# A change to a kernel

A Trainium2 kernel in raw Bass. Each change is traced through the code before it is run; then its result is given, and at the end why.

## The inputs

From the reference program:

~~~python
D_MODEL = 1024
BATCH = 1
SEQ = 256
DEPTH = 2
GRID_W = 64
CTX_LEN = 256
EPS = 1e-6
ROPE_BASE = 10000.0
QBLK = 128
HEAD_DIM = 64
SWA_HEADS = 4
SWA_KV_HEADS = 2
WINDOW = 128
DIFF_HEADS = 4
DIFF_QK_DIM = 32
DIFF_V_DIM = 64
MLA_HEADS = 4
MLA_Q_RANK = 192
MLA_KV_RANK = 128
MLA_NOPE = 64
MLA_ROPE = 32
MLA_V = 64
GDN_HEADS = 4
GDN_DK = 64
GDN_DV = 64
GDN_CONV = 5
GDN_CHUNK = 64
GDN_QKV = 2 * GDN_HEADS * GDN_DK + GDN_HEADS * GDN_DV
N_EXPERTS = 64
N_GROUPS = 8
TOPK_GROUPS = 4
TOP_K = 6
EXPERT_FF = 256
SHARED_FF = 256
ROUTED_SCALE = 2.5
MOE_BLOCK = 128
IN_SPLITS = (
    SWA_HEADS * HEAD_DIM,
    SWA_KV_HEADS * HEAD_DIM,
    SWA_KV_HEADS * HEAD_DIM,
    DIFF_HEADS * 2 * DIFF_QK_DIM,
    DIFF_HEADS * 2 * DIFF_QK_DIM,
    DIFF_HEADS * DIFF_V_DIM,
    MLA_Q_RANK,
    MLA_KV_RANK,
    MLA_ROPE,
    GDN_QKV,
    GDN_HEADS * GDN_DV,
    GDN_HEADS,
    GDN_HEADS,
    GDN_HEADS,
    GDN_HEADS,
)
IN_WIDTH = sum(IN_SPLITS)
~~~

The reference program's inputs, by name, type and shape:

~~~text
x: float32 [1, 256, 1024]
c: float32 [1, 1024]
ctx: float32 [1, 256, 1024]
c_ctx: float32 [1024]
w_ada: float32 [2, 1024, 6144]
b_ada: float32 [2, 6144]
norm1_g: float32 [2, 1024]
norm2_g: float32 [2, 1024]
w_in: float32 [2, 1024, 2672]
w_out: float32 [2, 1024, 1024]
swa_sinks: float32 [2, 4]
diff_lq1: float32 [2, 32]
diff_lk1: float32 [2, 32]
diff_lq2: float32 [2, 32]
diff_lk2: float32 [2, 32]
diff_norm_g: float32 [2, 64]
mla_q_norm_g: float32 [2, 192]
mla_kv_norm_g: float32 [2, 128]
mla_w_uq: float32 [2, 192, 384]
mla_w_ukv: float32 [2, 128, 512]
gdn_conv_w: float32 [2, 5, 768]
gdn_a_log_f: float32 [2, 4]
gdn_a_log_b: float32 [2, 4]
gdn_dt_bias_f: float32 [2, 4]
gdn_dt_bias_b: float32 [2, 4]
gdn_norm_g: float32 [2, 64]
moe_w_router: float32 [2, 1024, 64]
moe_bias: float32 [2, 64]
moe_w_gate: float32 [2, 64, 1024, 256]
moe_w_up: float32 [2, 64, 1024, 256]
moe_w_down: float32 [2, 64, 256, 1024]
shared_w_gate: float32 [2, 1024, 256]
shared_w_up: float32 [2, 1024, 256]
shared_w_down: float32 [2, 256, 1024]
final_norm_g: float32 [1024]
~~~

## The kernel

This version passes the check below. Parts that the changes do not touch are left out, as marked.

~~~python
from contextlib import ExitStack
import math
import numpy as np
import concourse.bass as bass
from concourse import mybir
from concourse.alu_op_type import AluOpType as ALU
ACT = mybir.ActivationFunctionType
AX = mybir.AxisListType
F32 = mybir.dt.float32
I32 = mybir.dt.int32
P = 128
D, KD = 1024, 1024 // P
SEQ = 256
T, NT, NLAT = 512, 4, 2
DEPTH = 2
IN_W = 2672
EPS = 1e-6
NE, TOPK, NG, TOPG = 64, 6, 8, 4
FF = 256
RING = 3
SLOT = KD * 768
# ... lines 22 to 38 left out
SLOTS = 4
def loads_of(l):
    first, n = [], 0
    for unit in moe_units(l):
# ... lines 43 to 96 left out
class Steps:
    def __init__(self, nc, ctx, known):
        self.nc, self.ctx, self.known, self.seen, self.count, self.sems = nc, ctx, known, {}, {}, {}
    def sem(self, name):
        if name not in self.sems:
            self.sems[name] = self.ctx.enter_context(self.nc.semaphore(name))
        return self.sems[name]
# ... lines 104 to 107 left out
    def done(self, engine, step, layer, *at, by=1):
        name = self.name(engine, step, layer)
        self.count[name] = self.count.get(name, 0) + by
        key = (engine, step, layer, *at)
        assert key not in self.seen, key
        self.seen[key] = self.count[name]
        return self.sem(name), by
    def after(self, engine, step, layer, *at):
# ... lines 116 to 126 stand in the diff
        done, after = st.done, st.after
        def sb(name, n, parts=P, dt=F32):
            return ctx.enter_context(nc.sbuf_tensor(name, [parts, n], dt))
# ... lines 130 to 132 left out
        ring = sb('ring', RING * SLOT)
        x_t = sb('x_t', KD * T)
        h_t = sb('h_t', KD * T)
        rows = [sb(f'rows{l}', P) for l in range(DEPTH)]
        cols = [sb(f'cols{l}', 118) for l in range(DEPTH)]
        BCW = 192 + 128 + 64 + 64 + 4 + 64 + 128 + 16
        bc = [sb(f'bc{l}', BCW) for l in range(DEPTH)]
        mod = [sb(f'mod{l}', 96) for l in range(DEPTH)]
        amp = [sb(f'amp{l}', 32) for l in range(DEPTH)]
# ... lines 142 to 146 left out
        bank = [ctx.enter_context(nc.psum_tensor(f'bank{b}', [P, 512], F32)) for b in range(8)]
        def C(name):
            return cst[:, CO[name][0]:CO[name][1]]
        def area(at, *dims, parts=P, dt=None):
            n = int(np.prod(dims))
            assert at + n <= ARENA, (at, n)
            v = arena[0:parts, at:at + n]
            if dt is not None:
                v = v.bitcast(dt)
            if len(dims) == 2:
                v = v.rearrange("p (a b) -> p a b", b=dims[1])
            if len(dims) == 3:
                v = v.rearrange("p (a b c) -> p a b c", b=dims[1], c=dims[2])
            return v, at + n
        ident, ones = C('ident'), C('ones')
        xT = x_t[:].rearrange("p (c t) -> p c t", t=T)
        hT = h_t[:].rearrange("p (c t) -> p c t", t=T)
        Y = h_t[:].rearrange("p (i n) -> p i n", n=D)
        SC = cond[:].rearrange("p (k m) -> p k m", m=32)
        lamt = small[:, 16:24]
        GNS = small[:, 64:80]
        NEXP = small[:, 80:88]
        DZ, at = area(0, NT, 272)
        GP, at_gdn = area(at, 6, 520)
        x_rows, _ = area(at_gdn, NT, D)
        AV, at = area(at_gdn, NT, 128)
        BV, at = area(at, NT, 256)
        QMT, at_pa = area(at, 4, T, parts=96)
        CC, _ = area(at, NT, 352)
        rstd_s, n_at = area(at, T)
        rstd_t, n_at = area(n_at, T)
        PA, at_pb = area(at_pa, NT, 384)
        QM, _ = area(at_pa, NT, 384)
        PX, _ = area(at_pa, 3, 512)
        PB, at_qa = area(at_pb, NT, 512)
        KMT, _ = area(at_pb, 4, T, parts=96)
        DD, _ = area(at_pb, NT, 8, 64)
        QAT, at = area(at_qa, 2, T)
        KAT, at = area(at, T)
# ... lines 186 to 198 stand in the diff
        PXT, _ = area(at_kf, 3, 512)
        SM, at = area(at, 512)
        NEGM, at = area(at, NT, 16)
        SUMS, at = area(at, NT, 16)
        RINV, at = area(at, NT, 16)
        ESINK, at = area(at, NT, 4)
        SST, at = area(at, NT, 4)
        GT, _ = area(NT * 272, NT, 768)
        CV = ring[:, 2 * SLOT:2 * SLOT + 6 * T].rearrange("p (c t) -> p c t", t=T)
        at = at_gdn + 6 * T
        GQ, at = area(at, NT, 512, parts=64)
        GK, at = area(at, NT, 512, parts=64)
        GA, at = area(at, NT, 8)
        GG, at = area(at, NT, 8)
        GB, at = area(at, NT, 8)
        GC, at = area(at, NT, 8)
        GN, at = area(at, NT, 8)
        GW, at_w = area(at, NT * 8)
        QSQ, _ = area(at_w, NT * 8, 64)
        GSQ, _ = area(at_w, NT * 4, 64)
# ... lines 219 to 232 left out
        YT, _ = area(at_gdn, KD, T)
        rstd2_s, at = area(0, T)
        rstd2_t, at = area(at, T)
        LG, at = area(at, NT, 64)
        CH, at = area(at, NT, 64)
        TOP8, at = area(at, NT * 8, 8)
        GSC, at = area(at, NT, 8)
        GT8, at = area(at, NT, 8)
        GIX, at = area(at, NT, 8, dt=I32)
        GIF, at = area(at, NT, 8)
        GMK, at = area(at, NT, 8)
        OHG, at = area(at, NT * 4, 8)
        E8, at = area(at, NT, 8)
        EIX, at = area(at, NT, 8, dt=I32)
        EIF, at = area(at, NT, 8)
        OH, at = area(at, NT * 6, 64)
        OH2, at = area(at, NT * 6, 64)
        WK, at = area(at, NT, 6)
        WS, at = area(at, NT)
        VC, at = area(at, NT, 64)
        VT, at = (arena[0:NE, at:at + T], at + T)
        LST, at = (arena[0:NE, at:at + T], at + T)
        LEFT, at = area(at, 1)
        COLS = NE * (T // CAP + 1)
        KEYS, at = area(at, NE, parts=NE)
        PERM, at = area(at, NE, parts=NE)
        RANKC, at = area(at, 8, parts=NE)
        MASK, at = area(at, NT, NE)
        EID, at = area(at, NE, parts=1, dt=I32)
        CODI, at = (arena[:, at:at + COLS].bitcast(I32), at + COLS)
        TOKI, at = (arena[:, at:at + COLS].bitcast(I32), at + COLS)
        cix, at = (arena[:, at:at + 3].bitcast(I32), at + 3)
        tix, at = (arena[:, at:at + 3].bitcast(I32), at + 3)
        at_sh = at
        HR, _ = area(at, NT // 2, D)
        xg, at = area(at, 3, D)
        SH1, _ = area(at, 2, T)
        SH2, _ = area(at + 2 * T, 2, T)
        xgT, at = area(at, 2, D)
        sg, at = area(at, 2, FF)
        hh, at = area(at, 2, FF)
        hhT, at = area(at, 2, FF)
        extra_at = ARENA - SLOT
        assert at <= extra_at, (at, extra_at)
# ... lines 277 to 299 stand in the diff
            return NLAT if latent(l) else NT
        WIN = [(0, 768, None), (768, 1536, None), (1536, 1632, (2400, 2672)), (1632, 2400, None)]
# ... lines 302 to 326 left out
        def m_sem(l, name):
            return st.sem(f'{name}_{l}')
# ... lines 329 to 333 left out
        def in_slot(l, r):
            return len(range(r, len(moe_units(l)), RING))
# ... lines 336 to 348 stand in the diff
                    for k0, k1 in ((0, 3), (3, 6), (6, 8)):
                        put(dst[:, k0:k1], src[:, k0:k1])
                if kind == 'ada':
                    by_rows(kview(v, 768), io['w_ada'][l].rearrange("(k p) n -> p k n", p=P)[:, :, 768 * j:768 * j + 768])
                if kind == 'in':
                    src = io['w_in'][l].rearrange("(k p) n -> p k n", p=P)
                    a, b, more = WIN[j]
                    if more:
                        dst = kview(v[:, 0:KD * 368], 368)
                        put(dst[:, :, 0:b - a], src[:, :, a:b])
                        for k in (0, 4):
                            put(dst[:, k:k + 4, b - a:368], src[:, k:k + 4, more[0]:more[1]])
                    else:
                        by_rows(kview(v, 768), src[:, :, a:b])
                if kind == 'mla':
                    for q in range(2):
                        put(v[0:96, 384 * q:384 * q + 384], io['mla_w_uq'][l, 96 * q:96 * q + 96, :])
                    put(v[:, 768:1280], io['mla_w_ukv'][l])
                if kind == 'out':
                    by_rows(kview(v[:, 0:KD * 512], 512), io['w_out'][l].rearrange("(k p) n -> p k n", p=P)[:, :, 512 * j:512 * j + 512])
                if kind == 'router':
                    by_rows(kview(v[:, 0:KD * NE], NE), io['moe_w_router'][l].rearrange("(k p) n -> p k n", p=P))
                if kind == 'shared':
                    gu, dn = expert_views(v)
# ... lines 373 to 383 stand in the diff
                gu, dn = expert_views(expert_slot(l, n))
                w = [io[k][l, e] if isinstance(e, int) else io[k][l, bass.ds(e, 1)].rearrange("o a b -> (o a) b")
                     for k in ('moe_w_gate', 'moe_w_up', 'moe_w_down')]
                sp.dma_start(gu[:, 0], w[0].rearrange("(p k) n -> p k n", k=KD)).then_inc(gu_sem, 16)
                sp.dma_start(gu[:, 1], w[1].rearrange("(p k) n -> p k n", k=KD)).then_inc(gu_sem, 16)
                sp.dma_start(dn, w[2].rearrange("(p k) n -> p k n", k=2)).then_inc(dn_sem, 16)
            def load_unit(l, u):
                unit, n0 = moe_units(l)[u], loads_of(l)[u]
                rows = [io[k][l] for k in ('moe_w_gate', 'moe_w_up', 'moe_w_down')]
                at_e = []
                for m, r in enumerate(unit):
# ... lines 395 to 397 left out
                    else:
                        e = sp.value_load(EID[0:1, r:r + 1], min_val=0, max_val=NE - 1)
                        at_e.append([w[bass.ds(e, 1)].rearrange("o a b -> (o a) b") for w in rows])
                    gu, _ = expert_views(expert_slot(l, n))
# ... lines 402 to 408 stand in the diff
                        sp.dma_start(gu[:, g], at_e[m][g].rearrange("(p k) n -> p k n", k=KD)).then_inc(st.sem(f'gu{n % SLOTS}_loaded'), 16)
                for m, r in enumerate(unit):
                    n = n0 + m
                    _, dn = expert_views(expert_slot(l, n))
                    if n >= SLOTS:
# ... lines 414 to 419 stand in the diff
                r8 = lambda v: v.rearrange("(k p) -> k p", p=P)
                row(0, 48, r8(io['b_ada'][l]))
                row(48, 8, r8(io['norm1_g'][l]))
                row(56, 8, r8(io['norm2_g'][l]))
                row(64, 8, r8(io['final_norm_g']))
                row(72, 8, r8(io['c'][0]))
# ... lines 426 to 436 stand in the diff
                             'diff_lq1', 'diff_lq2', 'diff_lk1', 'diff_lk2',
                             'gdn_a_log_f', 'gdn_a_log_b', 'gdn_dt_bias_f', 'gdn_dt_bias_b'):
                    src = io[name][l:l + 1, :]
                    n = src.shape[1]
                    sp.dma_start(bc[l][:, q:q + n], io[name][l].partition_broadcast(P)
                                 ).then_inc(*done('DMA', 'bc.all', l, name, by=16))
# ... lines 443 to 452 stand in the diff
                    load_unit(l, u)
                n_units, rounds = len(moe_units(l)), len(more_starts(l))
                sp.wait_ge(*after('DVE', 'rt.flag', l))
                with sp.If(sp.value_load(flags[0:1, l:l + 1], min_val=0, max_val=NE * CODES) > 0):
                    with sp.Fori(0, NE) as e:
                        sp.wait_ge(m_sem(l, 'down_done'), rounds * e + n_units)
                        load_expert(l, e, 0, m_sem(l, 'more_loaded'), m_sem(l, 'more_loaded'))
                    sp.wait_ge(m_sem(l, 'down_done'), NE * rounds + n_units)
# ... lines 461 to 518 left out
        TR = ([(lambda i, h=h: PA[:, i, P * h:P * h + P], QAT[:, h], P, 64 ** -0.5)
# ... lines 520 to 525 left out
        TM = ([(lambda i, h=h: QM[:, i, 96 * h:96 * h + 96], QMT[:, h], 96, 96 ** -0.5) for h in range(4)]
# ... lines 527 to 548 left out
        def _(pe):
            def mm(o, a, b, first=True, last=True):
                return pe.matmul(o, a, b, start=first, stop=last)
            def tr(o, a):
                return pe.transpose(o, a, ident[0:a.shape[0], 0:a.shape[0]])
            def wait(*step):
                pe.wait_ge(*after(*step))
            def squares_sum(l, norm, n):
                for c in range(KD):
# ... lines 558 to 572 stand in the diff
            for l in range(DEPTH):
                n_tok = P * tiles(l)
                if l == 0:
# ... lines 576 to 618 stand in the diff
                    n = scan_tokens(l, m)
# ... lines 620 to 630 stand in the diff
                    if k == 7:
# ... lines 632 to 634 left out
                    if k >= 8:
                        wait(evac_engine(k - 8), 'tr.out', l, k - 8)
# ... lines 637 to 644 stand in the diff
                    if v == 0:
                        wait('ACT', 'tr.out', l, 8)
                        wait('DVE', 'tr.out', l, 7)
# ... lines 648 to 650 left out
                    else:
                        if v == 4:
                            wait('DVE', 'tr.out', l, 9)
# ... lines 654 to 669 left out
                for step in range(U + 2):
                    u = step
                    if u < U:
                        i, m = divmod(u, 16)
                        q, k, _ = attention_map(i, m)
# ... lines 675 to 697 left out
                wait('DVE', 'att.y', l, tiles(l) - 1, 1)
# ... lines 699 to 768 left out
                wait('DVE', 'gdn.end', l)
                wait('DVE', 'dif.gain', l)
                for c in range(KD):
                    if c >= 4:
                        wait(evac_engine(c), 'yt.out', l, c - 4)
                    for i in range(tiles(l)):
                        last = tr(bank[c % 4][:, P * i:P * i + P], Y[:, i, P * c:P * c + P])
                    last.then_inc(*done('PE', 'yt.unit', l, c))
# ... lines 777 to 785 stand in the diff
                        last = mm(bank[4 + m % 4][:, 0:n_tok], w[:, k, P * (m % 4):P * (m % 4) + P], YT[:, k, 0:n_tok], k == 0, k == KD - 1)
                    last.then_inc(*done('PE', 'out.unit', l, m))
# ... lines 788 to 795 stand in the diff
                    last.then_inc(*done('PE', 'rt.logits', l, i))
                for i in range(tiles(l)):
                    for half in range(2):
                        if i >= 1:
                            wait('DVE' if half == 0 else 'ACT', 'rt.rows', l, i - 1, half)
# ... lines 801 to 809 stand in the diff
                        for k in range(KD):
                            last = mm(bank[4 + 2 * f + g][:, 0:n_tok], gu[:, g, k, P * f:P * f + P], hT[:, k, 0:n_tok], k == 0, k == KD - 1)
# ... lines 812 to 827 left out
                wait('DVE', 'rt.rows', l, tiles(l) - 1, 0)
# ... lines 829 to 903 left out
                with pe.If(pe.value_load(flags[0:1, l:l + 1], min_val=0, max_val=NE * CODES) > 0):
# ... lines 905 to 908 left out
                    with pe.Fori(0, NE) as e:
                        for k in range(more):
# ... lines 911 to 915 left out
                            gu, _ = expert_views(expert_slot(l, 0))
# ... lines 917 to 929 left out
                wait('DVE', 'comb.x', l, tiles(l) - 1, KD - 1)
# ... lines 931 to 938 left out
        def _(dve):
            def wait(*step):
                dve.wait_ge(*after(*step))
            def copy_out(k, dst, src, factor=1.0):
                if factor == 1.0:
                    return dve.tensor_copy(dst, src)
                return dve.tensor_scalar(dst, src, factor, None, ALU.mult)
            def tt(o, a, b, op=ALU.mult):
                return dve.tensor_tensor(o, a, b, op)
            def stt(o, a, s, b, op0=ALU.mult, op1=ALU.mult):
                return dve.scalar_tensor_tensor(out=o, in0=a, scalar=s, in1=b, op0=op0, op1=op1)
            def bcast(v, *shape):
                return v.unsqueeze(len(v.shape)).broadcast_to(tuple(shape))
            def rope(l, name, v, heads, dim, cos, sin, a, b):
                half = dim // 2
# ... lines 954 to 960 left out
                tt(b[:, :, :, half:dim], v[:, :, :, 0:half], s[:, :, :, half:dim]).then_inc(*done('DVE', name + '.prod', l))
                wait('DVE', name + '.prod', l)
                tt(v, a, b, ALU.add).then_inc(*done('DVE', name + '.sum', l))
            def inverse_root(l, norm, n):
# ... lines 965 to 973 stand in the diff
            for l in range(DEPTH):
                n_tok = P * tiles(l)
                streams = range(2) if not latent(l) else range(1)
# ... lines 977 to 996 stand in the diff
                wait('DVE', 'lam.prod', l)
                dve.tensor_reduce(lamt[:, 0:2], b[:, 516:580].rearrange("p (a n) -> p a n", n=32), AX.X, ALU.add
                                  ).then_inc(*done('DVE', 'lam.sum', l))
# ... lines 1000 to 1012 stand in the diff
                    if evac_engine(u) != 'DVE':
                        continue
                    if u < NT * len(PIECES):
                        pi, i = divmod(u, NT)
                        wait('PE', 'proj.unit', l, pi, i)
                        for dst, to, at_, n in piece_parts(l, pi, i):
                            last = dve.tensor_copy(*piece_views(dst, to, bank[u % 4], at_, n, i))
                    else:
                        m = u - NT * len(PIECES)
                        wait('PE', 'proj.dqkv', l, m)
# ... lines 1023 to 1025 left out
                    last.then_inc(*done('DVE', 'proj.out', l, u))
                    if u == 15:
                        wait('ACT', 'proj.out', l, 12)
                        wait('DVE', 'proj.out', l, 13)
                        rope(l, 'rope.a', PA[:, 0:2, :].rearrange("p i (h n) -> p i h n", n=64), 6, 64, C('cos_a'), C('sin_a'),
                             tA[:, 0:768], tB[:, 0:768])
                    if u == 17:
# ... lines 1033 to 1038 stand in the diff
                rope(l, 'rope.k', CC[:, 0:2, 320:352].rearrange("p i (h n) -> p i h n", n=32), 1, 32, C('cos_b'), C('sin_b'),
                     tA[:, 0:64], tB[:, 0:64])
# ... lines 1041 to 1045 left out
                wait('PE', 'tr.unit', l, 0)
                for k in range(1, len(TR), 2):
                    _, dst, r, f = TR[k]
# ... lines 1049 to 1060 left out
                for k in range(1, len(TM), 2):
                    _, dst, r, f = TM[k]
# ... lines 1063 to 1089 left out
                            dve.tensor_reduce(NEGM[:, i, m:m + 1], src, AX.X, ALU.max, negate=True).then_inc(*done('DVE', 'att.max', l, u))
# ... lines 1091 to 1098 left out
                                dve.tensor_reduce(RINV[:, i, m:m + 1], src, AX.X, ALU.max).then_inc(*done('DVE', 'att.rowmax', l, u))
# ... lines 1100 to 1109 left out
                        dve.tensor_copy(PXT[:, u % 3, 0:n], bank[2 + u % 2][:, 0:n]).then_inc(*done('DVE', 'att.pt', l, u))
# ... lines 1111 to 1139 left out
                dve.tensor_reduce(GNS[:, 0:4 * nt], DSQ[:, 0:4 * nt, :], AX.X, ALU.add).then_inc(*done('DVE', 'dif.ss', l))
# ... lines 1141 to 1150 left out
                tt(GA, ga, per_tile(b[:, 652:660]), ALU.add).then_inc(*done('DVE', 'gate.a', l))
                wait('DVE', 'gate.a', l)
                dve.tensor_scalar(GN, GA, -1.0, None, ALU.mult).then_inc(*done('DVE', 'gate.n', l))
# ... lines 1154 to 1156 left out
                dve.tensor_scalar(GB, GB, 1.0, None, ALU.add).then_inc(*done('DVE', 'gate.b1', l))
# ... lines 1158 to 1162 left out
                stt(GG, GA, -1.0, per_tile(NEXP)).then_inc(*done('DVE', 'gate.g', l))
                wait('DVE', 'gate.beta', l)
                dve.tensor_scalar(GN, GB, -1.0, None, ALU.mult).then_inc(*done('DVE', 'gate.nb', l))
                for n in range(1, 8, 2):
                    wait('PE', 'gt.unit', l, n)
                    dve.tensor_copy(GT[:, n // 2, 512:768], bank[n][:, 0:256]).then_inc(*done('DVE', 'gt.out', l, n))
                wait('ACT', 'qk.sq', l)
                dve.tensor_reduce(GW, QSQ, AX.X, ALU.add).then_inc(*done('DVE', 'qk.ss', l))
# ... lines 1171 to 1174 left out
                dve.tensor_scalar(gw3[:, :, 0:4], gw3[:, :, 0:4], 64 ** -0.5, None, ALU.mult).then_inc(*done('DVE', 'qk.qscale', l))
# ... lines 1176 to 1180 left out
                    dve.tensor_copy(GK[:, n // 2, :], bank[n][0:64, :]).then_inc(*done('DVE', 'gq.out', l, n))
                wait('PE', 'gc.unit', l)
                dve.tensor_copy(GC, bank[0][:, 0:32].rearrange("p (i n) -> p i n", n=8)).then_inc(*done('DVE', 'gc.out', l))
# ... lines 1184 to 1264 left out
                dve.tensor_reduce(GNS[:, 0:4 * nt], GSQ[:, 0:4 * nt, :], AX.X, ALU.add).then_inc(*done('DVE', 'gout.ss', l))
# ... lines 1266 to 1277 left out
                    dve.tensor_copy(YT[:, c, 0:n_tok], bank[c % 4][:, 0:n_tok]).then_inc(*done('DVE', 'yt.out', l, c))
# ... lines 1279 to 1294 left out
                    dve.tensor_copy(HR[:, i % 2, 0:512], bank[2][:]).then_inc(*done('DVE', 'rt.rows', l, i, 0))
# ... lines 1296 to 1315 left out
                dve.tensor_copy(GIF[:, 0:nt], GIX[:, 0:nt]).then_inc(*done('DVE', 'rt.gfloat', l))
# ... lines 1317 to 1326 left out
                dve.tensor_scalar(GMK[:, 0:nt], GMK[:, 0:nt], -1.0, 1e30, ALU.add, ALU.mult).then_inc(*done('DVE', 'rt.gbig', l))
# ... lines 1328 to 1339 left out
                dve.tensor_copy(EIF[:, 0:nt], EIX[:, 0:nt]).then_inc(*done('DVE', 'rt.efloat', l))
# ... lines 1341 to 1352 left out
                dve.tensor_scalar(MASK[:, 0:nt], VC[:, 0:nt], 0.0, None, ALU.is_gt).then_inc(*done('DVE', 'rt.mask', l))
# ... lines 1354 to 1357 left out
                dve.tensor_reduce(WK[:, 0:nt].rearrange("p i k -> p (i k)"), OH2[:, 0:6 * nt], AX.X, ALU.add).then_inc(*done('DVE', 'rt.w', l))
                wait('DVE', 'rt.w', l)
                dve.tensor_reduce(WS[:, 0:nt], WK[:, 0:nt], AX.X, ALU.add).then_inc(*done('DVE', 'rt.wsum', l))
# ... lines 1361 to 1466 left out
        def _(act):
            def wait(*step):
                act.wait_ge(*after(*step))
            def copy_out(dst, src, factor=1.0):
                return act.activation(dst, src, ACT.Copy, scale=factor)
            def func(o, a, f, **kw):
                return act.activation(o, a, f, **kw)
# ... lines 1474 to 1483 left out
            for c in range(0, KD, 2):
                wait('PE', 'start.x', 0, c)
                copy_out(xT[:, c], bank[(c + 1) % 8][:]).then_inc(*done('ACT', 'start.x', 0, c))
            for l in range(DEPTH):
                n_tok, nt = P * tiles(l), tiles(l)
                streams = range(2) if not latent(l) else range(1)
                md = mod[l][:].rearrange("p (m g) -> p m g", g=2)
# ... lines 1491 to 1494 left out
                else:
# ... lines 1496 to 1510 stand in the diff
                    if evac_engine(u) != 'ACT':
                        continue
                    if u < NT * len(PIECES):
                        pi, i = divmod(u, NT)
                        wait('PE', 'proj.unit', l, pi, i)
                        for dst, to, at_, n in piece_parts(l, pi, i):
                            last = copy_out(*piece_views(dst, to, bank[u % 4], at_, n, i))
                    else:
                        m = u - NT * len(PIECES)
                        wait('PE', 'proj.dqkv', l, m)
                        g = scan_tokens(l, m) // SEQ
# ... lines 1522 to 1527 stand in the diff
                    for q, (a_, n_) in enumerate(((0, 192), (192, 128))):
# ... lines 1529 to 1533 left out
                func(SST[:, :, 3], SST[:, :, 1], ACT.Sqrt, bias=eps, scale=1.0 / 128).then_inc(*done('ACT', 'lat.root', l))
                for k in range(0, len(TR), 2):
                    _, dst, r, f = TR[k]
# ... lines 1537 to 1545 left out
                for k in range(0, len(TM), 2):
                    _, dst, r, f = TM[k]
# ... lines 1548 to 1719 left out
            def wait(*step):
                pool.wait_ge(*after(*step))
            def tt(o, a, b, op=ALU.mult):
                return pool.tensor_tensor(o, a, b, op)
# ... lines 1724 to 1853 left out
~~~

## The check

Each version is built for the chip and then run in the instruction-level simulator with its race detector on. The run must end, and the outputs must be finite and agree with the reference within bounds. A version can fail by a data race, a semaphore race, a deadlock, NaN or inf, wrong values, a read of memory that it has not written, or a refusal by the build. The simulator fills memory that was never written with NaN and refuses most reads of bytes that still belong to an earlier tile.

## Change 1, to the kernel above

~~~diff
--- before.py
+++ after.py
@@ -116,11 +116,23 @@
         name = self.name(engine, step, layer)
         value = self.known[(engine, step, layer, *at)] if self.known else 1
         return self.sem(name), value
-def ring_chunks(l):
-    return ([('ada', j) for j in range(8)] + [('in', j) for j in range(4)] + [('mla', 0)]
-            + [('out', j) for j in range(2)] + [('router', 0), ('shared', 0)])
-PER_LAYER = len(ring_chunks(0))
-CHUNK = {kind: i for i, kind in reversed(list(enumerate(ring_chunks(0))))}
+LATE = [(0, j) for j in range(3, 8)] + [(1, j) for j in range(8)]
+def ring_chunks():
+    late = [(l, 'ada', j, 2) for l, j in LATE]
+    first = ([(0, 'ada', j, j) for j in range(3)] + [(0, 'in', 0, 0)] + late[:1] + [(0, 'in', 1, 1)] + late[1:5] + [(0, 'in', 2, 0)]
+             + late[5:9] + [(0, 'in', 3, 1)] + late[9:] + [(0, 'mla', 0, 0), (0, 'out', 0, 1), (0, 'out', 1, 0), (0, 'router', 0, 2),
+                                                          (0, 'shared', 0, 1)])
+    second = [(1, 'in', 0, 0), (1, 'in', 1, 1), (1, 'in', 2, 2), (1, 'in', 3, 0), (1, 'mla', 0, 1), (1, 'out', 0, 0), (1, 'out', 1, 1),
+              (1, 'router', 0, 2), (1, 'shared', 0, 0)]
+    return [first, second]
+SLOT_OF, TURN_OF, BEFORE = {}, {}, {}
+for _stage in ring_chunks():
+    _last = {}
+    for _l, _kind, _j, _s in _stage:
+        SLOT_OF[_l, _kind, _j] = _s
+        TURN_OF[_l, _kind, _j] = sum(1 for q in list(SLOT_OF)[:-1] if SLOT_OF[q] == _s)
+        BEFORE[_l, _kind, _j] = _last.get(_s)
+        _last[_s] = (_l, _kind, _j)
 def build(nc, io, out, known):
     with ExitStack() as ctx:
         st = Steps(nc, ctx, known)
@@ -186,13 +198,13 @@
         DQT, at = area(at, 2, T)
         tA, t_at = area(at_qa, 1024)
         tB, t_at = area(t_at, 1024)
-        RW, _ = area(at_qa, 2, 768)
         DSQ, t_at = area(at_qa, NT * 4, 64)
         DS2, t_at = area(t_at, NT * 4, 64)
         DKT, at = area(at, 2, T)
         CQT0, _ = area(at, 512)
         CQT, at = area(at, 2, T, parts=96)
         CKT, at = area(at, T)
+        RW, _ = area(at, 2, 768)
         KV, at = area(at, NT, 512)
         at_kf = at
         KF, at = area(at_kf, NT * 4, 96)
@@ -277,23 +289,27 @@
         yy = h_t[:, 0:3 * D].rearrange("p (a b) -> p a b", b=D)
         YR, at = area(at_sh, 12, D)
         YC, at = area(at, D)
-        def slot(n):
-            return ring[:, (n % RING) * SLOT:(n % RING + 1) * SLOT]
+        def slot(q):
+            return ring[:, q * SLOT:(q + 1) * SLOT]
         def chunk(l, kind, j=0):
-            return l * PER_LAYER + CHUNK[(kind, j)]
-        def loaded(n):
-            return st.sem(f'slot{n % RING}_loaded'), 48 * (n // RING + 1)
-        def used(n):
-            return st.sem('chunks_used'), n + 1
+            return slot(SLOT_OF[l, kind, j])
+        def loaded(l, kind, j=0):
+            return st.sem(f'slot{SLOT_OF[l, kind, j]}_loaded'), 48 * (TURN_OF[l, kind, j] + 1)
         def kview(v, n):
             return v.rearrange("p (k n) -> p k n", n=n)
+        EXPERT_AFTER = {1: ('out', 1), 2: ('router', 0), 3: ('shared', 0)}
         def expert_slot(l, n):
             if n % SLOTS == 0:
                 return arena[:, extra_at:extra_at + SLOT]
-            return slot((l + 1) * PER_LAYER + n % SLOTS - 1)
+            return chunk(l, *EXPERT_AFTER[n % SLOTS])
         def expert_views(v):
             gu = v[:, 0:2 * KD * FF].rearrange("p (g k n) -> p g k n", g=2, n=FF)
             return gu, v[:, 2 * KD * FF:].rearrange("p (c n) -> p c n", n=D)
+        MOD = [(0, j) for j in range(3)] + LATE
+        def rows_engine(t):
+            return 'DVE' if t < 3 else 'ACT'
+        def mod_views(l):
+            return mod[l][:].rearrange("p (m g) -> p m g", g=2), amp[l][:].rearrange("p (n c g) -> p n c g", n=2, g=2)
         def latent(l):
             return l == DEPTH - 1
         def tiles(l):
@@ -336,13 +352,15 @@
         block = ctx.enter_context(nc.Block())
         @block.sync
         def _(sp):
-            def load_chunk(l, i):
-                n, (kind, j) = l * PER_LAYER + i, ring_chunks(0)[i]
-                if l > 0 and i < RING:
+            def load_chunk(l, kind, j):
+                before = BEFORE[l, kind, j]
+                if kind == 'router':
+                    sp.wait_ge(*after('DVE', 'gdn.end', l))
+                elif before:
+                    sp.wait_ge(*freed(*before))
+                elif l > 0:
                     sp.wait_ge(m_sem(l - 1, 'down_done'), len(moe_units(l - 1)))
-                elif n >= RING:
-                    sp.wait_ge(*freed(n - RING))
-                v, s = slot(n), st.sem(f'slot{n % RING}_loaded')
+                v, s = chunk(l, kind, j), st.sem(f'slot{SLOT_OF[l, kind, j]}_loaded')
                 def put(dst, src):
                     sp.dma_start(dst, src).then_inc(s, 16)
                 def by_rows(dst, src):
@@ -373,11 +391,8 @@
                     put(gu[:, 0], io['shared_w_gate'][l].rearrange("(k p) n -> p k n", p=P))
                     put(gu[:, 1], io['shared_w_up'][l].rearrange("(k p) n -> p k n", p=P))
                     put(dn, io['shared_w_down'][l].rearrange("(k p) n -> p k n", p=P))
-            def freed(n):
-                l, (kind, j) = n // PER_LAYER, ring_chunks(0)[n % PER_LAYER]
-                if kind == 'in' and j == 3:
-                    return after('DVE', 'gdn.end', l)
-                return after('PE', *{'ada': ('mod.chunk', l, j), 'in': ('proj.unit', l, (1, 3, 4)[j % 3], NT - 1),
+            def freed(l, kind, j):
+                return after('PE', *{'ada': ('mod.chunk', l, j), 'in': ('proj.unit', l, (1, 3, 4)[j % 3], NT - 1) if j < 3 else ('proj.dqkv', l, 5),
                                      'mla': ('up.unit', l, 7), 'out': ('out.unit', l, 4 * j + 3),
                                      'router': ('rt.logits', l, tiles(l) - 1), 'shared': ('sh.down', l, KD - 1)}[kind])
             def load_expert(l, e, n, gu_sem, dn_sem):
@@ -402,7 +417,7 @@
                     if n >= SLOTS:
                         sp.wait_ge(m_sem(l, 'up_done'), unit_of(l, n - SLOTS) + 1)
                     elif n > 0:
-                        sp.wait_ge(*freed((l + 1) * PER_LAYER + n - 1 - RING))
+                        sp.wait_ge(*freed(l, *EXPERT_AFTER[n]))
                     else:
                         sp.wait_ge(*after('DVE', 'gdn.end', l))
                     for g in range(2):
@@ -414,6 +429,9 @@
                         sp.wait_ge(m_sem(l, 'down_done'), unit_of(l, n - SLOTS) + 1)
                     sp.dma_start(dn, at_e[m][2].rearrange("(p k) n -> p k n", k=2)).then_inc(st.sem(f'dn{n % SLOTS}_loaded'), 16)
             sp.dma_start(cst[:], io['cst']).then_inc(*done('DMA', 'cst.all', 0, by=16))
+            for s, name in enumerate(('x', 'ctx')):
+                sp.dma_start(x_rows[:, 2 * s:2 * s + 2, :], io[name][0].rearrange("(i p) n -> p i n", p=P)
+                             ).then_inc(*done('DMA', 'x.rows', 0, s, by=16))
             for l in range(DEPTH):
                 def row(dst, n, src):
                     sp.dma_start(rows[l][dst:dst + n, :], src).then_inc(*done('DMA', 'rows.all', l, dst, by=16))
@@ -426,11 +444,8 @@
                 row(80, 8, r8(io['c_ctx']))
                 row(88, 30, io['gdn_conv_w'][l].rearrange("a (k p) -> (a k) p", p=P))
                 if l == 0:
-                    for s, name in enumerate(('x', 'ctx')):
-                        sp.dma_start(x_rows[:, 2 * s:2 * s + 2, :], io[name][0].rearrange("(i p) n -> p i n", p=P)
-                                     ).then_inc(*done('DMA', 'x.rows', 0, s, by=16))
-                    for i in range(3):
-                        load_chunk(0, i)
+                    for j in range(3):
+                        load_chunk(0, 'ada', j)
             for l in range(DEPTH):
                 q = 0
                 for name in ('mla_q_norm_g', 'mla_kv_norm_g', 'diff_norm_g', 'gdn_norm_g', 'swa_sinks', 'moe_bias',
@@ -443,10 +458,10 @@
                     q += n
                 assert q == BCW
             for l in range(DEPTH):
-                for i in range(3 if l == 0 else 0, PER_LAYER):
-                    if i == PER_LAYER - 1:
+                for lw, kind, j, _ in ring_chunks()[l][3 if l == 0 else 0:]:
+                    if kind == 'shared':
                         load_unit(l, 0)
-                    load_chunk(l, i)
+                    load_chunk(lw, kind, j)
                 for u in range(1, len(moe_units(l))):
                     if u == FIXED:
                         sp.wait_ge(*after('DVE', 'rt.ids', l))
@@ -558,15 +573,28 @@
                     wait('ACT', norm + '.sq', l, c)
                     last = mm(bank[6][:, 0:n], ones, hT[:, c, 0:n], c == 0, c == KD - 1)
                 last.then_inc(*done('PE', norm + '.sum', l))
+            def modulate(lw, j, b):
+                pe.wait_ge(*loaded(lw, 'ada', j))
+                w = kview(chunk(lw, 'ada', j), 768)
+                for half in range(2):
+                    for k in range(KD):
+                        rows4 = slice(32 * (k % 4), 32 * (k % 4) + 32)
+                        last = mm(bank[b + half][rows4, 0:384], SC[:, k, :], w[:, k, 384 * half:384 * half + 384], k < 4, k >= 4)
+                last.then_inc(*done('PE', 'mod.chunk', lw, j))
+            def turn_modulation(t):
+                lw, j = MOD[t]
+                wait(rows_engine(t), 'mod.rows', lw, j)
+                for m in range(6):
+                    q = 112 * lw + 2 * (6 * j + m)
+                    last = mm(bank[7][:, q:q + 2], RW[:, t % 2, P * m:P * m + P], C('fold'))
+                last.then_inc(*done('PE', 'mod.turn', lw, j))
             wait('DMA', 'cst.all', 0)
-            for l in range(DEPTH):
-                wait('DMA', 'rows.all', l, 88)
-                last = tr(bank[0][:, 256 * l:256 * l + 118], rows[l][0:118, :])
-            last.then_inc(*done('PE', 'start.cols', 0))
+            wait('DMA', 'rows.all', 0, 88)
+            tr(bank[0][:, 0:118], rows[0][0:118, :]).then_inc(*done('PE', 'start.cols', 0))
             wait('DMA', 'x.rows', 0, 1)
             for c in range(KD):
                 if c == 7:
-                    wait('DVE', 'start.cols', 0, 1)
+                    wait('DVE', 'start.cols', 0, 0)
                 for i in range(NT):
                     last = tr(bank[(c + 1) % 8][:, P * i:P * i + P], x_rows[:, i, P * c:P * c + P])
                 last.then_inc(*done('PE', 'start.x', 0, c))
@@ -576,43 +604,42 @@
                     wait('ACT', 'start.sc', 0)
                     wait('ACT', 'start.x', 0, 6)
                     wait('DVE', 'start.x', 0, 3)
-                def turn_modulation(j):
-                    wait('DVE', 'mod.rows', l, j)
-                    for m in range(6):
-                        q = 2 * (6 * j + m)
-                        last = mm(bank[7][:, q:q + 2], RW[:, j % 2, P * m:P * m + P], C('fold'))
-                    last.then_inc(*done('PE', 'mod.turn', l, j))
-                for j in range(8):
-                    pe.wait_ge(*loaded(chunk(l, 'ada', j)))
-                    w = kview(slot(chunk(l, 'ada', j)), 768)
-                    if j >= 2:
-                        wait('DVE', 'mod.rows', l, j - 2)
-                    for half in range(2):
-                        for k in range(KD):
-                            rows4 = slice(32 * (k % 4), 32 * (k % 4) + 32)
-                            last = mm(bank[2 + 2 * (j % 2) + half][rows4, 0:384], SC[:, k, :], w[:, k, 384 * half:384 * half + 384],
-                                      k < 4, k >= 4)
-                    last.then_inc(*done('PE', 'mod.chunk', l, j))
-                    if j >= 1:
-                        turn_modulation(j - 1)
-                turn_modulation(7)
-                squares_sum(l, 'norm1', T)
-                wait('ACT', 'norm1.bias', l, KD - 1)
+                if l == 0:
+                    for j in range(3):
+                        if j >= 2:
+                            wait('DVE', 'mod.rows', 0, j - 2)
+                        modulate(0, j, 2 + 2 * (j % 2))
+                        if j >= 1:
+                            turn_modulation(j - 1)
+                    squares_sum(0, 'norm1', T)
+                    turn_modulation(2)
+                else:
+                    squares_sum(l, 'norm1', T)
+                def late_modulation(u):
+                    if l == 0 and u % 2 == 0:
+                        k = u // 2
+                        if k >= 1:
+                            wait('ACT', 'mod.rows', *LATE[k - 1])
+                        modulate(*LATE[k], 4)
+                        if k >= 1:
+                            turn_modulation(3 + k - 1)
                 for pi, (j, a, b, _) in enumerate(PIECES):
-                    n = chunk(l, 'in', j)
-                    pe.wait_ge(*loaded(n))
+                    pe.wait_ge(*loaded(l, 'in', j))
                     width = 368 if j == 2 else 768
-                    w = kview(slot(n)[:, 0:KD * width], width)
+                    w = kview(chunk(l, 'in', j)[:, 0:KD * width], width)
                     for i in range(NT):
                         u = NT * pi + i
                         if u >= 4:
                             wait(evac_engine(u), 'proj.out', l, u - 4)
                         for x, y in piece_spans(l, pi, i):
                             for k in range(KD):
+                                if u == 0:
+                                    wait('ACT', 'norm1.bias', l, k)
                                 last = mm(bank[u % 4][:, x:y], hT[:, k, P * i:P * i + P], w[:, k, a + x:a + y], k == 0, k == KD - 1)
                         last.then_inc(*done('PE', 'proj.unit', l, pi, i))
-                pe.wait_ge(*loaded(chunk(l, 'in', 3)))
-                w = kview(slot(chunk(l, 'in', 3)), 768)
+                        late_modulation(u)
+                pe.wait_ge(*loaded(l, 'in', 3))
+                w = kview(chunk(l, 'in', 3), 768)
                 for m in range(6):
                     u = NT * len(PIECES) + m
                     wait(evac_engine(u), 'proj.out', l, u - 4)
@@ -620,11 +647,19 @@
                     for k in range(KD):
                         last = mm(bank[u % 4][:, 0:n], w[:, k, P * m:P * m + P], hT[:, k, 0:n], k == 0, k == KD - 1)
                     last.then_inc(*done('PE', 'proj.dqkv', l, m))
+                    late_modulation(u)
+                if l == 0:
+                    turn_modulation(3 + len(LATE) - 1)
+                    wait('DMA', 'rows.all', 1, 88)
+                    tr(bank[6][:, 0:118], rows[1][0:118, :]).then_inc(*done('PE', 'start.cols', 1))
                 for k, (src, _, r, _) in enumerate(TR):
                     if k == 0:
                         wait('DVE', 'rope.a.sum', l)
+                    if k == 2 and l == 0:
+                        wait('DVE', 'start.cols', 0, 1)
                     if k == 3:
                         wait('DVE', 'rope.b.sum', l)
+                        wait('DVE', 'mod.bias', 1, 1)
                     if 4 <= k < 8:
                         u = (24, 25, 22, 23)[k - 4]
                         wait(evac_engine(u), 'proj.out', l, u)
@@ -637,8 +672,8 @@
                     for i in range(NT):
                         last = tr(bank[(k + 4) % 8][0:r, P * i:P * i + P], src(i))
                     last.then_inc(*done('PE', 'tr.unit', l, k))
-                pe.wait_ge(*loaded(chunk(l, 'mla')))
-                w = slot(chunk(l, 'mla'))
+                pe.wait_ge(*loaded(l, 'mla'))
+                w = chunk(l, 'mla')
                 for v in range(8):
                     i, o = v % 4, bank[(6 + v) % 8]
                     wait(evac_engine(v + 2), 'tr.out', l, v + 2)
@@ -777,9 +812,8 @@
                 wait('ACT', 'yt.out', l, 6)
                 wait('DVE', 'yt.out', l, 7)
                 for m in range(KD):
-                    n = chunk(l, 'out', m // 4)
-                    pe.wait_ge(*loaded(n))
-                    w = kview(slot(n)[:, 0:KD * 512], 512)
+                    pe.wait_ge(*loaded(l, 'out', m // 4))
+                    w = kview(chunk(l, 'out', m // 4)[:, 0:KD * 512], 512)
                     if m >= 4:
                         wait('DVE', 'out.x', l, m - 4, 0)
                     for k in range(KD):
@@ -788,8 +822,8 @@
                 wait('DVE', 'out.x', l, 6, 0)
                 squares_sum(l, 'norm2', n_tok)
                 wait('ACT', 'norm2.bias', l, KD - 1)
-                pe.wait_ge(*loaded(chunk(l, 'router')))
-                w = kview(slot(chunk(l, 'router'))[:, 0:KD * NE], NE)
+                pe.wait_ge(*loaded(l, 'router'))
+                w = kview(chunk(l, 'router')[:, 0:KD * NE], NE)
                 for i in range(tiles(l)):
                     for k in range(KD):
                         last = mm(bank[0][:, NE * i:NE * i + NE], hT[:, k, P * i:P * i + P], w[:, k, :], k == 0, k == KD - 1)
@@ -801,9 +835,8 @@
                         for c in range(4):
                             last = tr(bank[2 + half][:, P * c:P * c + P], hT[:, 4 * half + c, P * i:P * i + P])
                         last.then_inc(*done('PE', 'rt.rows', l, i, half))
-                n = chunk(l, 'shared')
-                pe.wait_ge(*loaded(n))
-                gu, dn = expert_views(slot(n))
+                pe.wait_ge(*loaded(l, 'shared'))
+                gu, dn = expert_views(chunk(l, 'shared'))
                 wait('DVE', 'out.x', l, KD - 1, 0)
                 for f in range(2):
                     for g in range(2):
@@ -965,9 +998,17 @@
                 wait('ACT', norm + '.root', l)
                 dve.reciprocal(v_rt[:, 0:n], v_rs[:, 0:n]).then_inc(*done('DVE', norm + '.rstd', l))
                 wait('DVE', norm + '.rstd', l)
+            def add_bias(lw, part, m0, m1):
+                md = mod_views(lw)[0]
+                tt(md[:, m0:m1], bank[7][:, 112 * lw + 2 * m0:112 * lw + 2 * m1].rearrange("p (m g) -> p m g", g=2),
+                   bcast(cols[lw][:, m0:m1], P, m1 - m0, 2), ALU.add).then_inc(*done('DVE', 'mod.bias', lw, part))
+                wait('DVE', 'mod.bias', lw, part)
+            def gain(lw, n):
+                md, am = mod_views(lw)
+                stt(am[:, n], md[:, 8 + 24 * n:16 + 24 * n], 1.0, bcast(cols[lw][:, 48 + 8 * n:56 + 8 * n], P, KD, 2), ALU.add, ALU.mult
+                    ).then_inc(*done('DVE', 'mod.gain', lw, n))
             wait('PE', 'start.cols', 0)
-            for l in range(DEPTH):
-                dve.tensor_copy(cols[l][:], bank[0][:, 256 * l:256 * l + 118]).then_inc(*done('DVE', 'start.cols', 0, l))
+            dve.tensor_copy(cols[0][:], bank[0][:, 0:118]).then_inc(*done('DVE', 'start.cols', 0, 0))
             for c in range(1, KD, 2):
                 wait('PE', 'start.x', 0, c)
                 dve.tensor_copy(xT[:, c], bank[(c + 1) % 8][:]).then_inc(*done('DVE', 'start.x', 0, c))
@@ -977,20 +1018,25 @@
                 md = mod[l][:].rearrange("p (m g) -> p m g", g=2)
                 am = amp[l][:].rearrange("p (n c g) -> p n c g", n=2, g=2)
                 b = bc[l]
-                for j in range(8):
-                    wait('PE', 'mod.chunk', l, j)
-                    if j >= 2:
-                        wait('PE', 'mod.turn', l, j - 2)
-                    for half in range(2):
-                        last = dve.tensor_copy(RW[:, j % 2, 384 * half:384 * half + 384], bank[2 + 2 * (j % 2) + half][:, 0:384])
-                    last.then_inc(*done('DVE', 'mod.rows', l, j))
-                wait('PE', 'mod.turn', l, 7)
-                tt(md, bank[7][:, 0:96].rearrange("p (m g) -> p m g", g=2), bcast(cols[l][:, 0:48], P, 48, 2), ALU.add
-                   ).then_inc(*done('DVE', 'mod.bias', l))
-                wait('DVE', 'mod.bias', l)
-                for n in range(2):
-                    stt(am[:, n], md[:, 8 + 24 * n:16 + 24 * n], 1.0, bcast(cols[l][:, 48 + 8 * n:56 + 8 * n], P, KD, 2), ALU.add, ALU.mult
-                        ).then_inc(*done('DVE', 'mod.gain', l, n))
+                if l == 0:
+                    for j in range(3):
+                        wait('PE', 'mod.chunk', 0, j)
+                        if j >= 2:
+                            wait('PE', 'mod.turn', 0, j - 2)
+                        for half in range(2):
+                            last = dve.tensor_copy(RW[:, j % 2, 384 * half:384 * half + 384], bank[2 + 2 * (j % 2) + half][:, 0:384])
+                        last.then_inc(*done('DVE', 'mod.rows', 0, j))
+                v_rs, v_rt = rstd_s, rstd_t
+                inverse_root(l, 'norm1', T)
+                if l == 0:
+                    wait('PE', 'mod.turn', 0, 2)
+                    add_bias(0, 0, 0, 18)
+                    gain(0, 0)
+                wait('DVE', 'mod.gain', l, 0)
+                for c in range(KD):
+                    for g in range(2):
+                        q = slice(SEQ * g, SEQ * g + SEQ)
+                        stt(hT[:, c, q], xT[:, c, q], am[:, 0, c, g:g + 1], rstd_t[:, q]).then_inc(*done('DVE', 'norm1.scale', l, c, g))
                 lam_init = 0.8 - 0.6 * math.exp(-0.3 * l)
                 wait('DMA', 'bc.all', l, 'gdn_dt_bias_b')
                 tt(b[:, 516:580], b[:, 516:580], b[:, 580:644]).then_inc(*done('DVE', 'lam.prod', l))
@@ -1000,13 +1046,6 @@
                 wait('ACT', 'lam.exp', l)
                 stt(lamt[:, 4:5], lamt[:, 3:4], -lam_init, lamt[:, 2:3], ALU.add, ALU.subtract).then_inc(*done('DVE', 'lam.neg', l))
                 dve.tensor_scalar(b[:, 320:384], b[:, 320:384], 1.0 - lam_init, None, ALU.mult).then_inc(*done('DVE', 'lam.gain', l))
-                v_rs, v_rt = rstd_s, rstd_t
-                inverse_root(l, 'norm1', T)
-                wait('DVE', 'mod.gain', l, 1)
-                for c in range(KD):
-                    for g in range(2):
-                        q = slice(SEQ * g, SEQ * g + SEQ)
-                        stt(hT[:, c, q], xT[:, c, q], am[:, 0, c, g:g + 1], rstd_t[:, q]).then_inc(*done('DVE', 'norm1.scale', l, c, g))
                 wait('ACT', 'norm1.bias', l, KD - 1)
                 wait('Pool', 'pad.zero', l)
                 for u in range(NT * len(PIECES) + 6):
@@ -1033,6 +1072,17 @@
                         wait('DVE', 'rope.a.sum', l)
                         rope(l, 'rope.b', PB[:, 0:2, :].rearrange("p i (h n) -> p i h n", n=32), 16, 32, C('cos_b'), C('sin_b'),
                              tA, tB)
+                if l == 0:
+                    wait('PE', 'mod.turn', 0, 7)
+                    add_bias(0, 1, 18, 48)
+                    gain(0, 1)
+                    wait('PE', 'start.cols', 1)
+                    dve.tensor_copy(cols[1][:], bank[6][:, 0:118]).then_inc(*done('DVE', 'start.cols', 0, 1))
+                    wait('DVE', 'start.cols', 0, 1)
+                    wait('PE', 'mod.turn', 1, 7)
+                    add_bias(1, 1, 0, 48)
+                    gain(1, 0)
+                    gain(1, 1)
                 wait('ACT', 'lat.root', l)
                 dve.reciprocal(SST[:, :, 2:4], SST[:, :, 2:4]).then_inc(*done('DVE', 'lat.rstd', l))
                 wait('DVE', 'rope.b.sum', l)
@@ -1496,15 +1546,15 @@
                     wait('DVE', 'comb.x', l - 1, NT - 1, KD - 1)
                 squares(l, 'norm1', T)
                 root(l, 'norm1', T, rstd_s)
-                wait('DVE', 'lam.sum', l)
-                func(lamt[:, 2:4], lamt[:, 0:2], ACT.Exp).then_inc(*done('ACT', 'lam.exp', l))
-                func(NEXP, b[:, 644:652], ACT.Exp).then_inc(*done('ACT', 'lam.alog', l))
                 for c in range(KD):
                     for g in range(2):
                         wait('DVE', 'norm1.scale', l, c, g)
                         q = slice(SEQ * g, SEQ * g + SEQ)
                         last = func(hT[:, c, q], hT[:, c, q], ACT.Identity, bias=md[:, c, g:g + 1])
                     last.then_inc(*done('ACT', 'norm1.bias', l, c))
+                wait('DVE', 'lam.sum', l)
+                func(lamt[:, 2:4], lamt[:, 0:2], ACT.Exp).then_inc(*done('ACT', 'lam.exp', l))
+                func(NEXP, b[:, 644:652], ACT.Exp).then_inc(*done('ACT', 'lam.alog', l))
                 wait('Pool', 'pad.zero', l)
                 wait('DVE', 'norm1.scale', l, KD - 1, 1)
                 for u in range(NT * len(PIECES) + 6):
@@ -1522,6 +1572,13 @@
                         last = copy_out(GP[:, m].rearrange("p (g n) -> p g n", g=2)[:, 0:g, 2:258],
                                         bank[u % 4][:, 0:SEQ * g].rearrange("p (g n) -> p g n", g=g))
                     last.then_inc(*done('ACT', 'proj.out', l, u))
+                    if l == 0:
+                        t = 3 + u // 2
+                        wait('PE', 'mod.chunk', *MOD[t])
+                        wait('PE', 'mod.turn', *MOD[t - 2])
+                        for half in range(2):
+                            last = copy_out(RW[:, t % 2, 384 * half:384 * half + 384], bank[4 + half][:, 0:384])
+                        last.then_inc(*done('ACT', 'mod.rows', *MOD[t]))
                 wait('DVE', 'proj.out', l, 19)
                 wait('ACT', 'proj.out', l, 18)
                 for i in range(NT):
~~~

### Trace

1. Hunks in order.
- `ring_chunks` becomes two stage lists with explicit slots; SLOT_OF, TURN_OF, BEFORE.
- RW moves in the arena from `at_qa` to the place of KV.
- `slot`, `chunk`, `loaded`, `EXPERT_AFTER`, MOD, `rows_engine`, `mod_views`.
- SP: `load_chunk` and `freed` take (l, kind, j); x rows load earlier; three ada loads first.
- PE: `modulate`, `turn_modulation`; columns of layer 1 turned late into bank 6; 13 ada chunks spread over projection units, banks 4, 5 and 7.
- DVE: `add_bias`, `gain`, three early chunks, norm1 earlier, a late block after the unit loop.
- ACT: lam work moves behind norm1.bias; evacuates late modulation rows.

2. Slot counts. Slot 2 receives ada 2, 13 late chunks and the router in stage one. TURN_OF counts earlier keys of the same slot; `[:-1]` drops the key just inserted. Ada 2 has turn 0, so the threshold is 48; LATE[0] has 96; LATE[12] has 14*48 = 672; layer 0 router 720. Each kind shown makes three puts of 16. Issue follows list order, and a load into a slot waits for PE to consume the predecessor, which itself waited for the full count. No increment of a later load can meet an earlier wait.

3. Can the SP queue block PE? First trips: in 0 waits mod.chunk 0, LATE[0] waits mod.chunk 2, in 1 waits mod.chunk 1. LATE[1..4] need chunks consumed at u=0,2,4,6, all served by in 0. in 2 needs u=7; LATE[5] needs u=8, served by in 1, already queued. in 3 needs u=15; LATE[9] needs u=16, served by in 2. LATE[12] needs LATE[11], consumed at u=22, served by in 3. mla needs u=19. The queue advances. Layer 1 starts all three slots on `down_done`.

4. Slot 2 also holds CV. The old layout put in 3 in slot 2 in both layers (chunk numbers 11 and 26), and PE read that slot through proj.dqkv 5. The CV writer is left out. LATE[12] is read at u=24, before dqkv 5 in PE order, and MATMULs complete in program order, so a wait covering dqkv 5 covers it. The router waits gdn.end. Expert slots are 0, 2, 1 in layer 0 and 1, 2, 0 in layer 1, all distinct, waiting on the chunks that last held them.

5. RW: 1536 floats inside KV's 2048, so there is no growth. tA and tB cover at_qa to at_qa+2048; RW begins after QAT, KAT, DQT, DKT, CQT and CKT, at at_qa+5120, so rope at u=15 does not touch it. x_rows ends at at_gdn+4096, below at_qa. KV comes from up.unit, after the last turn in PE order.

6. ACT/PE handshake. evac_engine's body is unprinted; printed waits put even units on ACT (12, 18) and odd on DVE (13, 19). For u=0, ACT uses t=3, waits mod.chunk LATE[0] and turn MOD[1]. PE at u=2 waits ACT mod.rows LATE[0], modulates LATE[1], turns t=3. Middle, u=12: t=9 needs turn 7, issued by PE at u=10. Last, u=24: t=15 needs turn 13, issued at u=22. PE then runs `turn_modulation(15)`. The thirteen even units match len(LATE)=13; there is no cycle.

7. Banks before the late loop. Bank 6 is rewritten by squares_sum after start.x 5 on DVE; PE has waited DVE mod.rows 0, which follows the start.x copies. Banks 2, 3 are released by turn 2's wait, 4, 5 by turn 1's. `add_bias(0, 0, 0, 18)` reads bank 7; PE next writes bank 7 at u=2, after norm1.bias, which follows norm1.scale, which follows `wait('DVE', 'mod.bias', lw, part)`. Ordered.

8. Bank 7 after the loop. DVE's last unit is u=25, on `wait('PE', 'proj.dqkv', l, m)` with m=5. Its next lines are `wait('PE', 'mod.turn', 0, 7)` and `add_bias(0, 1, 18, 48)`, reading bank 7 columns 36 to 95 on all partitions. MOD (0,7) is t=7, turned at u=10, so that wait is long met.

9. What may PE be doing then? Its order is: dqkv 4, modulate LATE[12], turn 14, dqkv 5, then `turn_modulation(3 + len(LATE) - 1)`, t=15. That writes bank 7 at q = 112+2*(42+m), columns 196 to 207, after waiting only for ACT mod.rows (1,7). Turn 14 is ordered before DVE through dqkv 5; turn 15 is not.

10. Does any other line order them? The DVE wait for `'PE', 'start.cols', 1` would cover turn 15, but it stands after `add_bias(0, 1, 18, 48)` and `gain(0, 1)`. ACT's rows wait for PE and not for DVE. PE's `wait('DVE', 'mod.bias', 1, 1)` guards only TR k=3. So a TensorE write and a VectorE read of bank 7 in all four quadrants are unordered. The bytes are disjoint, but the Trainium skill's PSUM page says a different address in one bank and quadrant still collides, and asks for guarding by bank × quadrant. In time they are close: both follow dqkv 5, with DVE's evacuation on one side and six small matmuls on the other.

11. Remaining places. TR k=0, 1 reuse banks 4, 5 after turn 15's wait; k=2 waits start.cols 0,1. am[:, 1] is read only in norm2; several later DVE waits on its own steps follow gain. The lam move makes no cycle: ACT lam.exp follows norm1.bias, whose scales DVE has issued first. inverse_root has v_rs and v_rt assigned before its call. Layer 1's columns reach DVE before layer 1. The ACT lines producing start.sc are left out, so whether they wait on start.cols 0,0 or 0,1 is not settled.

12. Weighing: loads, slots, RW and handshakes close. The open finding is bank 7, `add_bias(0, 1, 18, 48)` against turn 15, unordered on every schedule though disjoint in bytes. A checker that guards banks should report it in layer 0; one that compares only bytes would let the version through. The forecast is a PSUM bank conflict, with moderate confidence.

Verdict before the run: it fails with a data race (chance of passing: 42 in 100).

### Result

The version failed with a data race.

~~~text
PsumBankConflict: PSUM bank conflict (core 0): DVE READ(bank7) and the earlier PE WRITE(bank7) both use PSUM bank 7, partitions 0-31, and nothing orders them: the earlier instruction is PE instruction #601 and engine DVE is only synchronized with PE instructions through #595.
Prior Instruction I-3311 :  PE Matmult out=[dt.float32@bank7_set+206:[[512, 128], [1, 2]]] in=[dt.float32@cst_set+2777:[[2845, 128], [1, 2]], dt.float32@arena_set+17904:[[21296, 128], [1, 128]]] start_tensor_calc=True stop_tensor_calc=True tile_size=(128, 128) tile_position=(0, 0)  update:S[PE_mod_1]++1
Current Instruction I-12097 : DVE TensorTensor wait:S[PE_mod_0]>=16 out=[dt.float32@mod0_set+36:[[96, 128], [1, 60]]] in=[dt.float32@bank7_set+36:[[512, 128], [1, 60]], dt.float32@cols0_set+18:[[118, 128], [1, 30], [0, 2]]] op=AluOpType.add  update:S[DVE_mod_0]++1
~~~

## Trying a fix

Step 10 found this fault. PE matmul I-3311 writes bank7_set+206, the m = 5 column pair of turn 15. DVE I-12097 reads from bank7_set+36, which is `add_bias(0, 1, 18, 48)`. The read has to wait for `mod.turn` (1, 7), not (0, 7).

~~~diff
--- before.py
+++ after.py
@@ -1074,5 +1074,5 @@
                              tA, tB)
                 if l == 0:
-                    wait('PE', 'mod.turn', 0, 7)
+                    wait('PE', 'mod.turn', 1, 7)
                     add_bias(0, 1, 18, 48)
                     gain(0, 1)
~~~

Turn 15 is the last bank 7 write before TR k=3, which already waits for DVE `mod.bias` (1, 1), so both late reads become exclusive. Waiting for it covers the earlier turns too. Turn 15 needs only ACT rows of unit 24 and earlier DVE units, so no cycle appears. No count or space changes. The remaining risk is a later fault at left-out lines, such as the CV writer in slot 2. Chance of passing: 82 in 100.

The patched version passed the check.

The pass confirms that waiting for `'mod.turn', 1, 7` orders the read behind turn 15; the patched version was not run on a chip. It cures the fault and gives up only the overlap of `add_bias(0, 1, 18, 48)` and `gain(0, 1)` with the end of PE's turns. `add_bias(1, 1, 0, 48)` already stood behind that wait, whose second copy is now redundant.

## Why change 1 failed

The rule that decides the case is the PSUM page's: two engines must be kept apart by bank × quadrant, disjoint columns included. A wait for the turn that wrote the columns read is therefore not enough when a further turn into the bank is not ordered against the read. Before the change DVE waited for turn 7, the last of its layer's eight turns into bank 7, so PE had no further turn of that layer to write there.

On a chip, overlap in time raises `PSUM_COLLISION` and can corrupt the read; not run.

The trace in hindsight. Steps 8 to 10 decided it: DVE's stale wait, turn 15 at columns 196 to 207, and the covering wait placed too late. Step 4 is false in "slot 2 in both layers (chunk numbers 11 and 26)": the old list has 17 entries per layer, so layer 1's in 3 is chunk 28, slot 1. Step 12's doubt, whether the checker guards banks or bytes, is settled: banks. Steps 4, 6 and 11 rested on left-out lines: the CV writer, `evac_engine`'s body and the start.sc lines. The patched version passed with those lines as they are, and no second fault showed.

To carry over. When two engines use one PSUM bank, check each access of one against every access of the other in the same bank and quadrant, whatever the columns. For a VectorE read and a TensorE write, either the read must wait for the write or the write must wait for the read; a wait for the matmul that wrote the columns read does not cover later writes into the bank.
